# A change to a kernel

A Trainium2 kernel in raw Bass. Each change is traced through the code before it is run; then its result is given, and at the end why.

## The inputs

From the reference program:

~~~python
D_MODEL = 2048
BATCH = 1
SEQ = 256
DEPTH = 2
N_MIXERS = 3
EPS = 1e-6
Q_BLOCK = 128
MLSTM_HEADS = 8
MLSTM_DV = D_MODEL // MLSTM_HEADS
MLSTM_DQK = MLSTM_DV // 2
MLSTM_CHUNK = 128
MLSTM_CONV = 3
MLSTM_QK_CH = 2 * MLSTM_HEADS * MLSTM_DQK
MLSTM_COLS = MLSTM_QK_CH + 2 * MLSTM_HEADS * MLSTM_DV + 4 * MLSTM_HEADS
MLA_HEADS = D_MODEL // 128
MLA_NOPE = 128
MLA_ROPE = 64
MLA_DV = 128
MLA_KV_RANK = 512
ROPE_BASE = 10000.0
MLA_COLS = MLA_HEADS * (MLA_NOPE + MLA_ROPE) + MLA_KV_RANK + MLA_ROPE
DIL_GROUPS = ((128, 1), (512, 4), (2048, 16))
DIL_HEADS = D_MODEL // 256
DIL_DH = 128
DIL_COLS = len(DIL_GROUPS) * 3 * DIL_HEADS * DIL_DH
N_EXPERTS = 16
N_GROUPS = 4
EXPERTS_PER_GROUP = N_EXPERTS // N_GROUPS
TOP_K = 2
D_EXPERT = D_MODEL // 4
kernel_name = "hybrid_mlstm_mla_dilated_moe_encoder"
~~~

The reference program's inputs, by name, type and shape:

~~~text
x: float32 [1, 256, 2048]
norm_mix: float32 [2, 2048]
norm_ffn: float32 [2, 2048]
a_w_in: float32 [1, 2048, 6176]
a_conv_w: float32 [1, 3, 2048]
a_gate_b: float32 [1, 32]
a_out_norm: float32 [1, 2048]
a_w_out: float32 [1, 2048, 2048]
b_w_in: float32 [1, 2048, 3648]
b_kv_norm: float32 [1, 512]
b_w_ukv: float32 [1, 512, 4096]
b_q_norm: float32 [1, 192]
b_k_norm: float32 [1, 192]
b_w_out: float32 [1, 2048, 2048]
c_w_in: float32 [0, 2048, 9216]
c_q_norm: float32 [0, 3, 128]
c_k_norm: float32 [0, 3, 128]
c_w_out: float32 [0, 1024, 2048]
router_w: float32 [2048, 16]
router_b: float32 [16]
moe_w_gate: float32 [2, 16, 2048, 512]
moe_w_up: float32 [2, 16, 2048, 512]
moe_w_down: float32 [2, 16, 512, 2048]
~~~

## The kernel

This version passes the check below. Parts that the changes do not touch are left out, as marked.

~~~python
import concourse.bass as bass
from concourse import mybir
from contextlib import ExitStack
P = 128
D = 2048
SEQ = 256
NT = SEQ // P
DC = D // P
EPS = 1e-6
UNIT_K = 4
UNIT_C = 512
RING = 8
# ... lines 13 to 18 left out
HEADS_B = 16
# ... lines 20 to 27 left out
N_EXP = 16
# ... lines 29 to 33 left out
SLOTS = 64
# ... lines 35 to 40 left out
C_ONE = 256
C_IOTA = 384
C_MASK = 640
C_LT = 896
C_COS = 912
# ... lines 46 to 51 stand in the diff
V_KV = 112
V_ROWS = 116
V_OUT = 116
# ... lines 55 to 57 left out
U_O = U_V + 16
U_AOUT = U_O + 16
U_MOE0 = U_AOUT + 16
WIDE = 2 * RING
# ... lines 62 to 68 left out
def places():
    slots, turns, held = [], [], [0] * WIDE
# ... lines 71 to 89 left out
PLACE, TURN = places()
S_CKV = U_MOE0
S_PAIRS = S_CKV + 4
S_BOUT = S_PAIRS + 5 * (HEADS_B // 2)
# ... lines 94 to 101 left out
OUT_BANKS = (((6, 7), (0, 1), (2, 3), (0, 1)), ((6, 7), (4, 5), (1, 3), (0, 2)))
# ... lines 103 to 108 left out
    def __init__(self, eng, sem, base=0):
        self.eng, self.sem, self.base, self.n = eng, sem, base, 0
# ... lines 111 to 114 left out
def trunk(nc, w, out):
# ... lines 116 to 119 left out
    AX = mybir.AxisListType
    ds = bass.ds
    ctx = ExitStack()
    with ctx:
        def sb(name, shape, dt=f32):
            return ctx.enter_context(nc.sbuf_tensor(name, shape, dt))
        sems = {}
        def sem(name):
            if name not in sems:
                sems[name] = ctx.enter_context(nc.semaphore(name))
            return sems[name]
# ... lines 131 to 133 left out
        def at(name, offset, shape, dt=f32):
            return nc.alloc_sbuf_tensor_at(name, shape, dt, offset=offset)
        def sb(name, shape, dt=f32):
            n = 4
            for d in shape[1:]:
                n *= d
            offset, top[0] = top[0], top[0] + (n + 31) // 32 * 32
            assert top[0] <= nc.sbuf_usable_end, (name, top[0])
            return at(name, offset, shape, dt)
        X = sb("X", [P, NT, D])
        XN = sb("XN", [P, NT, D])
# ... lines 145 to 147 left out
        HI = [sb(f"HI{s}", [P, UNIT_K, UNIT_C], f32r) for s in range(2)]
# ... lines 149 to 152 left out
        ring, LO = [], []
# ... lines 154 to 160 left out
        CON = sb("CON", [P, C_ALL])
# ... lines 162 to 165 left out
        SSQ = sb("SSQ", [P, 8])
        FLAG = sb("FLAG", [P, 2], i32)
        SM = sb("SM", [P, 2, 8])
        SMA = sb("SMA", [P, 2, NT * HEADS_A])
        MPB = sb("MPB", [P, NT])
        ONES_R = sb("ONES_R", [64, P], f32r)
        RSB = sb("RSB", [P, SEQ])
# ... lines 173 to 178 stand in the diff
        ONES = CON[:, C_ONE:C_ONE + P]
        AREA_W = 13760
        area_at = top[0]
        AREA = sb("AREA", [P, AREA_W])
        WGP = [at(f"WG_{n}", area_at + 4 * a, [P, DC, P], f32r) for n, a in (("hi", 4096), ("lo", 6144))]
        WKRP = [at(f"WKR_{n}", area_at + 4 * a, [P, DC, ROPE], f32r) for n, a in (("hi", 10680), ("lo", 11704))]
        CKH = at("CKH", area_at + 4 * 11704, [P, RC, SEQ], f32r)
        CKL = at("CKL", area_at + 4 * 12728, [P, RC, SEQ], f32r)
        def carve(whole, limit, sizes):
            at_, views = 0, {}
            for name, shape in sizes:
                n = 1
                for s in shape:
                    n *= s
                v = whole[:, at_:at_ + n]
                if len(shape) == 2:
                    v = v.rearrange("p (a b) -> p a b", a=shape[0])
                if len(shape) == 3:
                    v = v.rearrange("p (a b c) -> p a b c", a=shape[0], b=shape[1])
                views[name] = v
                at_ += n
            assert at_ <= limit, at_
            return views
# ... lines 202 to 220 left out
        b_["WKR"] = AREA[:, 9656:10680].rearrange("p (c n) -> p c n", c=DC)
        b_["T4"] = AREA[:, 4608:6656].rearrange("p (a b) -> p a b", a=4)
        KRX = AREA[0:ROPE, 7424:7680]
        XNT = XNF.rearrange("p (n a b) -> p n a b", n=8, a=4)
        DIAG = a_["R"].rearrange("p (t c) -> p t c", t=NT)
        SQUARE = a_["QKT"].rearrange("p a b -> p (a b)")[:, 0:D]
        def gate_types(v, y):
# ... lines 228 to 242 stand in the diff
        def pair_slots(v):
            return v.rearrange("p (s y n) -> p s y n", s=2, y=2)
        rows_ = carve(AREA, AREA_W, [("ROWS", (P,)), ("ROWS2", (P,))])
        ROWS, ROWS2 = rows_["ROWS"], rows_["ROWS2"][0:16, :]
        def hb(p, at, shape):
            n = 1
            for s in shape:
# ... lines 250 to 265 left out
        def vec(at, n=1):
# ... lines 267 to 271 left out
        def unit_arrived(eng, u):
            eng.wait_ge(sem(f"unit_loaded_{PLACE[u]}"), 16 * TURN[u])
# ... lines 274 to 294 left out
        def stream(s):
            return s if s < S_CKV else s - S_CKV + U_CKV
# ... lines 297 to 300 left out
        def _(sp):
            used = sem("unit_used")
            def unit(u, src, i=0):
# ... lines 304 to 308 left out
                sp.dma_start(flat(slot) if len(src.shape) == 2 else slot[:, :, 0:src.shape[-1]], src)\
                    .then_inc(sem(f"unit_loaded_{PLACE[u]}"), 16)
# ... lines 311 to 326 left out
            def experts(layer, base):
# ... lines 328 to 338 left out
                def double(u, src):
                    room(u)
                    sp.dma_start(flat4(DOUBLE[PLACE[u]]), src).then_inc(sem(f"unit_loaded_{PLACE[u]}"), 16)
# ... lines 342 to 353 left out
                for k in range(2):
                    for e in range(2):
                        if k == 0:
                            room(u + 2 * e)
                        sp.dma_start(DOUBLE[PLACE[u + 2 * e]][:, k, :, :].rearrange("p k c -> p (k c)"), half(srcs[-2 + e], k))\
                            .then_inc(sem(f"unit_loaded_{PLACE[u + 2 * e + k]}"), 16)
            def small_loads():
                sp.dma_start(a_["WG"], w["a_w_in"][0].rearrange("(c p) n -> p c n", p=P)[:, :, QK_CH + 2 * D:])\
                    .then_inc(sem("wg_loaded"), 16)
                sp.dma_start(CON[:, C_TRI:C_ALL], w["consts"][:, C_TRI:C_ALL]).then_inc(sem("tables_loaded"), 16)
# ... lines 364 to 372 left out
            for t in range(NT):
                sp.dma_start(X[:, t, :], w["x"][0, t * P:(t + 1) * P, :]).then_inc(sem(f"x_loaded_{t}"), 16)
# ... lines 375 to 389 left out
            for i in range(HEADS_B // 2):
                for n in range(4):
                    unit(U_PAIRS + 5 * i + n, b_in[n][:, :, i * PAIR_Q:(i + 1) * PAIR_Q])
                if i == 0:
                    sp.wait_ge(sem("x_final"), 8)
                    sp.dma_start(b_["QG"], w["b_q_norm"].broadcast_to([P, DQ_B])).then_inc(sem("qk_gains"), 16)
                    sp.dma_start(b_["KG"], w["b_k_norm"].broadcast_to([P, DQ_B])).then_inc(sem("qk_gains"), 16)
# ... lines 397 to 401 left out
            for d in range(4):
                sp.wait_ge(sem("x_final"), 8 + 2 * d + 2)
                cols = slice(UNIT_C * d, UNIT_C * (d + 1))
                sp.dma_start(out.rearrange("b (t p) d -> p (b t) d", p=P)[:, :, cols], X[:, :, cols]).then_inc(sem("stored"), 16)
            sp.wait_ge(sem("stored"), 16 * 4)
        @block.gpsimd
        def _(pool):
            pool.dma_start(VFF[:, :, :].rearrange("p l (q k) -> p l q k", k=2 * UNIT_K),
                           w["norm_ffn"].rearrange("l (q p k) -> p l q k", p=P, k=2 * UNIT_K)).then_inc(sem("gains_loaded"), 16)
            for part in WGP:
                pool.memset(part[:, :, :].bitcast(f32), 0.0).then_inc(sem("wg_zeroed"), 1)
            pool.memset(GBC[:, :], 0.0).then_inc(sem("wg_zeroed"), 1)
            for g in range(4):
                pool.wait_ge(sem("x0_hi"), g + 1)
                o = (slice(None), slice(4 * g, 4 * g + 4), slice(0, P))
                pool.tensor_tensor(XTL[o], XNT[:, g, :, :], XTH[o], ALU.subtract).then_inc(sem("x0_low"), 1)
            for n in range(8):
                g, t = divmod(n, NT)
                pool.wait_ge(sem("xt_hi"), n + 1)
                pool.tensor_tensor(pair_slots(HTL[:, t, g, 0:4 * P]), pair_slots(a_["T"][:, t, :]),
                                   head_slots(HTH, g, slice(t * P, (t + 1) * P)), ALU.subtract).then_inc(sem("xt_ready"), 1)
            for l in range(2):
                if l:
                    for n in range(8):
# ... lines 426 to 428 left out
                        pool.tensor_tensor(XTL[o], b_["T4"][:, n % 4, :].rearrange("p (a b) -> p a b", a=4), XTH[o],
                                           ALU.subtract).then_inc(sem("xt_ready"), 1)
                    for g in range(4):
                        pool.wait_ge(sem("ot_hi"), g + 1)
                        pool.tensor_tensor(XTL[:, 4 * g:4 * g + 4, :], b_["OT"][:, 4 * g:4 * g + 4, :],
                                           XTH[:, 4 * g:4 * g + 4, :], ALU.subtract).then_inc(sem("ot_ready"), 1)
# ... lines 435 to 449 left out
        def _(pe):
            used = sem("unit_used")
# ... lines 452 to 455 left out
                last.then_inc(sem("turned"), 1)
            def three(out, l, r, first, last):
# ... lines 458 to 471 stand in the diff
            def HTP(k, t):
                g, kk = divmod(k, 4)
                return HTH[:, 2 * g + kk // 2 + 8 * (kk % 2), t * P:(t + 1) * P], HTL[:, t, g, kk * P:(kk + 1) * P]
            def CKT(k, t):
                return CKH[:, k, t * P:(t + 1) * P], CKL[:, k, t * P:(t + 1) * P]
            def router_side(l, free, before):
                def turn(b):
                    for t in range(NT):
                        pe.wait_ge(sem(free), before + 2 * b + t + 1)
# ... lines 481 to 514 left out
            for b in range(4):
                for n in range(4):
# ... lines 517 to 520 left out
                    pe.wait_ge(sem("lo_ready"), u + 1)
                    if b == 1 and n == 0:
                        pe.wait_ge(sem("roots_copied"), 1)
                    for ch in range(4):
                        if b >= 2 and n == 0:
                            pe.wait_ge(sem("qk_free"), 4 * (b - 2) + ch + 1)
                        for kk in range(UNIT_K):
                            k = UNIT_K * n + kk
                            part = [v[:, kk, ch * P:(ch + 1) * P] for v in (HI[u % 2], LO[PLACE[u]])]
# ... lines 530 to 558 left out
            for h in range(HEADS_A):
# ... lines 560 to 575 left out
                else:
                    pe.wait_ge(sem("v_free"), 2 * (D // UNIT_C))
# ... lines 578 to 598 left out
                if h % 2 == 0 and h:
                    for t in range(NT):
                        pe.wait_ge(sem("xn_ready"), h - 1 + t)
                        turn_tokens(XN, h // 2 - 1, t, 1 - t)
                for j in range(4):
                    d, c = divmod(j, 2)
                    if j >= 2:
                        pe.wait_ge(sem("intra_ready"), 4 * h + j - 1)
                    pe.matmul(PS[:, (5, 2)[j % 2], 0:DV_A + 1], a_["DT"][:, d, c * P:(c + 1) * P],
                              VA[:, c, h, 0:DV_A + 1], start=True, stop=True).then_inc(sem("intra_done"), 1)
# ... lines 609 to 615 stand in the diff
            for k in range(3):
                head_unit(k)
            pe.wait_ge(sem("intra_ready"), 4 * HEADS_A)
            pe.wait_ge(sem("inter_read"), HEADS_A)
            for t in range(NT):
                pe.wait_ge(sem("xn_ready"), 7 + t)
                turn_tokens(XN, 3, t, 2 + t)
# ... lines 623 to 638 left out
            head_unit(14)
            head_unit(15)
            turn(3)
# ... lines 642 to 654 stand in the diff
                    turn_tokens(X, g, t, N2_BANKS[g] + t)
# ... lines 656 to 665 stand in the diff
                            c = 4 * g + k
                            for t in range(NT):
                                last = pe.matmul(PS[:, bank, k * P:(k + 1) * P], XN[:, t, c * P:(c + 1) * P],
                                                 m_["SEL"][:, t, :], start=(t == 0), stop=(t == NT - 1))
                        last.then_inc(sem(m + "gathered"), 1)
# ... lines 671 to 680 left out
                def pair(m, j, arrived, slot, consumed, whole, following, prev, own, first=False):
                    def finished(mm, n):
                        if not whole:
                            mm.then_inc(consumed, 1)
                        elif n % 2:
                            mm.then_inc(consumed, 2)
                    if not first:
# ... lines 688 to 694 stand in the diff
                                    pe.wait_ge(sem(m + "xg_ready"), 4 * j + 2 * q + k + 1)
                                units = [8 * q + 4 * up + 2 * e + k for e in range(2)]
                                for n in units:
                                    arrived(n)
                                for kk in range(UNIT_K):
                                    c = 8 * q + UNIT_K * k + kk
# ... lines 701 to 737 left out
                        pe.wait_ge(sem(m + "xg_ready"), 4 * j + 8)
                    if own:
# ... lines 740 to 746 stand in the diff
                        if n % 2 == 0 or (i == PAIRS - 1 and n >= PAIR_UNITS - HALVES):
                            unit_arrived(pe, u0 + n)
                    if i == PAIRS - 1:
# ... lines 750 to 767 left out
                with pe.Else():
# ... lines 769 to 772 left out
                    pe.drain()
# ... lines 774 to 787 left out
            def q_unit(i, n):
                if n == 0 and i:
                    pe.wait_ge(sem("q_read"), 2 * i)
                token_unit(S_PAIRS + 5 * i + n, (6, 7), XTP, UNIT_K * n, n == 0, n == 3)
            def kv_unit(i):
                if i:
                    pe.wait_ge(sem("kv_read"), 2 * i)
                token_unit(S_PAIRS + 5 * i + 4, (4, 5), CKT, 0, True, True)
# ... lines 796 to 802 stand in the diff
                    pe.wait_ge(sem("o_copied"), 2 * i)
                for p in range(2):
# ... lines 805 to 902 left out
        def _(act):
            load = act.dma_start
            load(CON[:, C_ID:C_ID + P], w["consts"][:, C_ID:C_ID + P]).then_inc(sem("consts_loaded"), 16)
# ... lines 906 to 910 left out
            def high(s):
                u, n = stream(s), width(s)
                unit_arrived(act, u)
                if s >= 2:
                    act.wait_ge(sem("unit_used"), stream(s - 2) + 1)
                act.activation(HI[s % 2][:, :, 0:n], ring[PLACE[u]][:, :, 0:n], ACT.Copy).then_inc(sem("hi_ready"), 1)
# ... lines 917 to 926 left out
            for t in range(NT):
# ... lines 928 to 930 left out
                act.activation(SQUARE, X[:, t, :], ACT.Square, accum_out=SSQ[:, t:t + 1]).then_inc(sem("squares"), 1)
            act.wait_ge(sem("means"), 1)
            act.activation(SSQ[:, 4:6], SSQ[:, 2:4], ACT.Sqrt).then_inc(sem("roots"), 1)
            def sigmoid(c):
                act.wait_ge(sem("conv_done"), c + 1)
                act.activation(a_["SGC"][:, c % 2, :], a_["CT"][:, c % 2, :], ACT.Sigmoid).then_inc(sem("conv_sig"), 1)
            for u in range(2, U_V + 4):
                high(u)
                if u == 3:
                    act.wait_ge(sem("roots_spread"), 1)
                    act.activation(RSB[:, :], PS[:, 7, 0:SEQ], ACT.Copy).then_inc(sem("roots_copied"), 1)
                if u == 4:
                    act.wait_ge(sem("wg_loaded"), 16)
                    act.wait_ge(sem("wg_zeroed"), 2)
                    for y in range(2):
                        act.activation(gate_types(WGP[0], y), a_["WG"].rearrange("p c (d y h) -> p c d y h", d=2, y=2)[:, :, :, y, :],
                                       ACT.Copy).then_inc(sem("few_hi"), 1)
# ... lines 948 to 951 left out
            def v_copy(b):
                act.wait_ge(sem("unit_used"), U_V + 4 * b + 4)
                if b == 0:
                    act.wait_ge(sem("gate_rows"), 1)
                for t in range(NT):
                    act.activation(a_["VA"][:, t, 2 * b:2 * b + 2, 0:DV_A],
                                   PS[:, 2 * (b % 2) + t, :].rearrange("p (a b) -> p a b", a=2), ACT.Copy,
                                   scale=SSQ[:, 6 + t:7 + t])\
# ... lines 960 to 963 left out
            act.activation(a_["T1"][0:ROW, :], a_["T1"][0:ROW, :], ACT.Exp, scale=-1.0).then_inc(sem("gate_functions"), 1)
# ... lines 965 to 977 left out
            act.activation(RQ[0:ROW, 2, :], a_["T2"][0:ROW, :], ACT.Exp, scale=-1.0).then_inc(sem("rows_ready_act"), 1)
# ... lines 979 to 983 left out
            act.drain().then_inc(sem("o_free"), 2)
# ... lines 985 to 992 left out
            for h in range(HEADS_A):
                u = U_O + 2 * h
                act.wait_ge(sem("k_turned"), h + 1)
                for d in range(2):
                    last = act.activation(a_["KW"][:, d, :], PS[:, 2, d * P:(d + 1) * P], ACT.Copy,
                                          scale=a_["COLT"][:, 4 * d + 3, h + 32 * d:h + 32 * d + 1])
# ... lines 999 to 1003 left out
                act.activation(a_["Z"], a_["Z"], ACT.Exp, scale=-1.0).then_inc(sem("decay_ready"), 1)
# ... lines 1005 to 1009 left out
                if h % 2:
                    act.wait_ge(sem("unit_used"), u + 2)
                    if h >= 3:
                        act.wait_ge(sem("xt_ready"), h - 1)
                    for t in range(NT):
                        act.activation(a_["OGS"][:, t, :], PS[:, 6 + t, :], ACT.Sigmoid,
                                       scale=SSQ[:, 6 + t:7 + t]).then_inc(sem("o_free"), 1)
# ... lines 1017 to 1028 left out
            def squares(l, free, before, b):
                for t in range(NT):
                    act.wait_ge(sem(free), before + 2 * b + t + 1)
                    xs = (slice(None), t, slice(UNIT_C * b, UNIT_C * (b + 1)))
                    act.activation(XN[xs], X[xs], ACT.Square, accum_out=SSB[:, t, b:b + 1])\
                        .then_inc(sem("square_parts"), 1)
# ... lines 1035 to 1046 stand in the diff
                    act.wait_ge(sem("xt_tmp"), 8 + n + 1)
                    act.activation(XTH[:, 4 * g:4 * g + 4, t * P:(t + 1) * P],
                                   b_["T4"][:, n % 4, :].rearrange("p (a b) -> p a b", a=4), ACT.Copy).then_inc(sem("xt_hi"), 1)
            def experts(l, base):
                act.wait_ge(sem("logits"), l + 1)
                act.wait_ge(sem("ffn_norm"), 2 * l + 1)
# ... lines 1053 to 1062 stand in the diff
                    act.wait_ge(sem(m + "a_turned"), j + 1)
                    act.activation(m_["AT"], ps4(7), ACT.Copy).then_inc(sem(m + "at_ready"), 1)
                    for d in range(4):
# ... lines 1066 to 1073 left out
                with act.Fori(0, PAIRS) as i:
                    pair("m_", i + LAYER_PAIRS * l, lambda n: act.wait_ge(sem("unit_used"), base + PAIR_UNITS * i + n))
# ... lines 1076 to 1082 left out
                with act.Else():
                    act.drain()
                    for name, per in OVER_ACT:
                        act.sem_inc(sem("m_" + name), per * OVER_PAIRS)
# ... lines 1087 to 1100 left out
            act.activation(WKRP[0][:, :, :], b_["WKR"], ACT.Copy).then_inc(sem("few_hi"), 1)
            rooted(1)
            high(S_PAIRS)
            act.wait_ge(sem("unit_used"), U_CKV + 4)
            act.wait_ge(sem("ffn_norm"), 2)
            for t in range(NT):
                act.activation(b_["CKV"][:, t, :], PS[:, t, :], ACT.Copy, scale=RST[:, t:t + 1]).then_inc(sem("ckv_copied"), 1)
            high(S_PAIRS + 1)
            act.wait_ge(sem("krope_done"), 1)
            act.activation(KRX, PS[0:ROPE, 4, 0:SEQ], ACT.Copy).then_inc(sem("krope_copied"), 1)
            act.wait_ge(sem("ckv_means"), 1)
            act.activation(SSQ[:, 4:6], SSQ[:, 2:4], ACT.Sqrt).then_inc(sem("ckv_roots"), 1)
# ... lines 1113 to 1121 left out
            def q_copy(i):
                act.wait_ge(sem("unit_used"), U_PAIRS + 5 * i + 4)
                if i:
                    act.wait_ge(sem("qk_normed"), 2 * i)
                for t in range(NT):
                    act.activation(b_["QP"][:, t, :], PS[:, 6 + t, 0:PAIR_Q], ACT.Copy,
                                   scale=RST[:, t:t + 1]).then_inc(sem("q_read"), 1)
            def kv_copy(i):
                act.wait_ge(sem("unit_used"), U_PAIRS + 5 * i + 5)
                for t in range(NT):
                    act.activation(b_["KVP"][:, 2 * (i % 2) + t, :], PS[:, 4 + t, :], ACT.Copy).then_inc(sem("kv_read"), 1)
            def roots(i):
                act.wait_ge(sem("qk_means"), i + 1)
                act.activation(b_["RT"], b_["SS"], ACT.Sqrt).then_inc(sem("qk_roots"), 1)
            def heads_copy(i):
                for p in range(2):
                    act.wait_ge(sem("nope_turned"), 2 * i + p + 1)
                    act.activation(QKN[p], PS[:, 2 * p, :], ACT.Copy).then_inc(sem("nope_ready"), 1)
                act.wait_ge(sem("rope_turned"), i + 1)
                act.activation(QKR, PS[:, 1, :], ACT.Copy).then_inc(sem("rope_ready"), 1)
# ... lines 1142 to 1152 left out
            def o_copy(i):
                for p in range(2):
                    h = 2 * i + p
                    act.wait_ge(sem("o_done"), h + 1)
                    act.activation(b_["OT"][:, h, :], PS[:, 2 * p, 0:SEQ], ACT.Copy).then_inc(sem("o_copied"), 1)
            def out_high(g):
                act.wait_ge(sem("o_copied"), 4 * g + 4)
                act.activation(XTH[:, 4 * g:4 * g + 4, :], b_["OT"][:, 4 * g:4 * g + 4, :], ACT.Copy).then_inc(sem("ot_hi"), 1)
# ... lines 1161 to 1199 left out
            for n in range(9, 13):
                high(S_BOUT + n)
            for b in range(4):
                if b < 3:
# ... lines 1204 to 1209 stand in the diff
            tt, ts, stt, red = dve.tensor_tensor, dve.tensor_scalar, dve.scalar_tensor_tensor, dve.tensor_reduce
            dve.wait_ge(sem("vectors_turned"), 1)
# ... lines 1212 to 1214 left out
            link = Chain(dve, sem("vector_chain"))
            def low(s):
                u, n = stream(s), width(s)
                dve.wait_ge(sem("hi_ready"), s + 1)
                tt(LO[PLACE[u]][:, :, 0:n], ring[PLACE[u]][:, :, 0:n], HI[s % 2][:, :, 0:n], ALU.subtract)\
                    .then_inc(sem("lo_ready"), 1)
# ... lines 1221 to 1232 left out
            def first_low(g):
                dve.wait_ge(sem("x0_hi"), 4 + g + 1)
                o = (slice(None), slice(4 * g, 4 * g + 4), slice(P, 2 * P))
                tt(XTL[o], XNT[:, 4 + g, :, :], XTH[o], ALU.subtract).then_inc(sem("x1_low"), 1)
# ... lines 1237 to 1246 left out
            ts(SSQ[:, 2:4], SSQ[:, 0:2], 1.0 / D, EPS, ALU.mult, ALU.add).then_inc(sem("means"), 1)
# ... lines 1248 to 1251 left out
            dve.wait_ge(sem("roots"), 1)
            link(dve.reciprocal(SSQ[:, 6:8], SSQ[:, 4:6]))
            ts(DIAG[:, 0, :], IDENT, SSQ[:, 6:7], None, ALU.mult)
            ts(DIAG[:, 1, :], IDENT, SSQ[:, 7:8], None, ALU.mult).then_inc(sem("diag_ready"), 1)
            PAD, CT, SGC = a_["PAD"], a_["CT"], a_["SGC"]
            def conv(c):
                p = c % 2
                dve.wait_ge(sem("unit_used"), U_QK + 4 * (c // 4) + 4)
# ... lines 1260 to 1296 left out
            stt(T1[0:ROW, :], LF[0:ROW, :], -1.0, LF[0:ROW, :], ALU.mult, ALU.max).then_inc(sem("abs_ready"), 1)
# ... lines 1298 to 1328 left out
            dve.drain().then_inc(sem("scans_done"), 1)
# ... lines 1330 to 1332 left out
            COLT, RSEL, Z, NS, DEN = (a_[n] for n in ("COLT", "RSEL", "Z", "NS", "DEN"))
# ... lines 1334 to 1344 left out
            def scale_heads(g):
# ... lines 1346 to 1348 left out
                for t in range(NT):
                    for h in (2 * g, 2 * g + 1):
                        xb = XN[:, t, h * DV_A:(h + 1) * DV_A]
                        last = stt(xb, xb, SMA[:, 1, 8 * t + h:8 * t + h + 1],
                                   a_["OGS"][:, t, (h % 2) * DV_A:(h % 2 + 1) * DV_A], ALU.mult, ALU.mult)
                    last.then_inc(sem("xn_ready"), 1)
            def heads_turned(g, banks):
                for t in range(NT):
                    dve.wait_ge(sem("turned"), 2 * g + t + 1)
# ... lines 1358 to 1363 stand in the diff
                def col(c, q, d):
                    return COLT[:, 4 * c + q, h + 32 * d:h + 32 * d + 1]
# ... lines 1366 to 1379 left out
                tt(a_["DT"], Z, PS[:, 0:1, 0:SEQ].broadcast_to([P, 2, SEQ]), ALU.mult).then_inc(sem("dt_ready"), 1)
# ... lines 1381 to 1414 left out
                if h % 2:
                    ts(pair_sums(0, h // 2), pair_sums(0, h // 2), 1.0 / DV_A, EPS, ALU.mult, ALU.add)\
                        .then_inc(sem("head_sums"), 1)
            low(U_AOUT + 2)
            scale_heads(3)
# ... lines 1420 to 1427 stand in the diff
                for t in range(NT):
                    dve.wait_ge(sem("x_turned"), 8 * l + 2 * b + t + 1)
                    tt(XTF[l][:, 4 * b:4 * b + 4, t * P:(t + 1) * P], ps4(4 + t), vec4(gain + 4 * b), ALU.mult)\
                        .then_inc(sem("x_columns"), 1)
            def rooted(n, out):
                dve.wait_ge(sem("square_parts"), 8 * (n + 1))
                link(red(SSQ[:, 0:2], SSB[:, :, :], AX.X, ALU.add))
                ts(SSQ[:, 2:4], SSQ[:, 0:2], 1.0 / D, EPS, ALU.mult, ALU.add).then_inc(sem("means"), 1)
# ... lines 1436 to 1497 stand in the diff
                        dve.wait_ge(sem(m + "scattered"), 8 * j + 2 * d + t + 1)
                        xs = X[:, t, d * UNIT_C:(d + 1) * UNIT_C]
                        tt(xs, PS[:, 2 + t, :], xs, ALU.add).then_inc(sem(counted), 1)
# ... lines 1501 to 1509 left out
                def pair(m, j, following, prev, own, i, first):
# ... lines 1511 to 1516 left out
                    tt(m_["SIG"], PS[:, 0, :], m_["SIG"], ALU.mult).then_inc(sem(m + "a_ready"), 1)
                    dve.wait_ge(sem(m + "a_ready"), 2 * j + 1)
                    tt(m_["A"].rearrange("p (c k j) -> p c j k", c=2, k=2), PS[:, 1, :].rearrange("p (c j k) -> p c j k", c=2, k=2),
                       m_["SIG"].rearrange("p (c j k) -> p c j k", c=2, k=2), ALU.mult).then_inc(sem(m + "a_ready"), 1)
# ... lines 1521 to 1526 left out
                    for d in range(4):
                        dve.wait_ge(sem(m + "y_ready"), 4 * j + d + 1)
                        stt(YL[:, d, :], PS[:, 4 + d, :], m_["GS"], YH[:, d, :], ALU.mult, ALU.subtract)\
                            .then_inc(sem(m + "y_low"), 1)
                    if own:
                        added(m, j)
                m = "m_"
# ... lines 1534 to 1539 stand in the diff
                    pair(m, i + first, True, True, False, i, 0)
                flag = dve.value_load(FLAG[0:1, l:l + 1], min_val=0, max_val=1)
                pair(m, PAIRS - 1 + first, False, True, False, PAIRS - 1, 0)
                ends = PAIRS - 1 + first
                with dve.If(flag > 0):
                    added(m, ends)
                    dve.drain().then_inc(sem(f"over_free_{l}"), 4)
                    with dve.Fori(0, EXTRA) as q:
                        with dve.Fori(0, PAIRS) as i:
                            j = q * PAIRS + i + PAIRS + LAYER_PAIRS * l
                            first = (q + 1) * SLOTS
# ... lines 1551 to 1553 left out
                    dve.drain().then_inc(sem("x_final"), 8)
# ... lines 1555 to 1559 left out
                with dve.Else():
# ... lines 1561 to 1569 left out
                    dve.drain().then_inc(sem(m + "x_added"), 8)
# ... lines 1571 to 1596 left out
            tt(WKRP[1][:, :, :], b_["WKR"], WKRP[0][:, :, :], ALU.subtract).then_inc(sem("few_lo"), 1)
# ... lines 1598 to 1611 left out
            ts(SSQ[:, 2:4], SSQ[:, 0:2], 1.0 / RANK, EPS, ALU.mult, ALU.add).then_inc(sem("ckv_means"), 1)
# ... lines 1613 to 1615 left out
            for t in range(NT):
                ts(CKV[:, t, :], CKV[:, t, :], SSQ[:, 6 + t:7 + t], None, ALU.mult).then_inc(sem("ckv_normed"), 1)
# ... lines 1618 to 1622 left out
            for t in range(NT):
                dve.wait_ge(sem("ckt_hi"), t + 1)
                tt(CKL[:, :, t * P:(t + 1) * P], b_["T"][:, t, :].rearrange("p (a b) -> p a b", a=4),
                   CKH[:, :, t * P:(t + 1) * P], ALU.subtract).then_inc(sem("ckt_ready"), 1)
# ... lines 1627 to 1641 left out
            def k_sums(i):
# ... lines 1643 to 1650 left out
                ts(SS, SS, 1.0 / DQ_B, EPS, ALU.mult, ALU.add).then_inc(sem("qk_means"), 1)
# ... lines 1652 to 1740 left out
def constants():
    import numpy as np
    c = np.zeros((P, C_ALL), np.float32)
    p, f = np.arange(P)[:, None], np.arange(P)[None, :]
# ... lines 1745 to 1754 stand in the diff
        cos, sin = np.cos(ang), np.sin(ang)
        c[:, C_COS + t * ROPE:C_COS + (t + 1) * ROPE] = np.concatenate([cos, cos], 1)
        c[:, C_SIN + t * ROPE:C_SIN + (t + 1) * ROPE] = np.concatenate([-sin, sin], 1)
    return c
def kernel(**inputs):
    import numpy as np
# ... lines 1761 to 1770 left out
~~~

## The check

Each version is built for the chip and then run in the instruction-level simulator with its race detector on. The run must end, and the outputs must be finite and agree with the reference within bounds. A version can fail by a data race, a semaphore race, a deadlock, NaN or inf, wrong values, a read of memory that it has not written, or a refusal by the build. The simulator fills memory that was never written with NaN and refuses most reads of bytes that still belong to an earlier tile.

## Change 1, to the kernel above

~~~diff
--- before.py
+++ after.py
@@ -46,6 +46,7 @@
 C_SIN = C_COS + 2 * ROPE
 C_ALL = C_SIN + 2 * ROPE
 MASKED = 1e30
+TINY = 1.1754944e-38
 V_MIX = 0
 V_FFN = 32
 V_CONV = 64
@@ -173,6 +174,7 @@
         GBC = sb("GBC", [P, 2])
         RST = sb("RST", [P, NT])
         SSB = sb("SSB", [P, NT, D // UNIT_C])
+        TRI_R, ONE_R = (sb(f"{n}_R", [P, P], f32r) for n in ("TRI", "ONE"))
         PS = ctx.enter_context(nc.psum_tensor("PS", [P, 8, 512], f32))
         IDENT = CON[:, C_ID:C_ID + P]
         TRI = CON[:, C_TRI:C_TRI + P]
@@ -228,15 +230,16 @@
             return v.rearrange("p c (y d h) -> p c y d h", y=2, d=2)[:, :, y, :, 0:HEADS_A]
         HB = [XNF[:, 0:3072], b_["HB"]]
         SQ = XNF[:, 3072:4096]
-        m_ = carve(AREA, 9392, [
+        m_ = carve(AREA, 9104, [
             ("XT", (DC, SEQ)), ("SEL", (2, P)), ("SELG", (2, P)), ("XG", (DC, P)), ("SIG", (F,)), ("A", (F,)),
             ("AT", (FC, P)), ("GP", (NT, 2)), ("GS", (1,)),
-            ("SC", (NT, N_EXP)), ("SR", (NT, N_EXP)), ("MK", (NT, N_EXP)), ("GATE", (NT, N_EXP)),
+            ("SC", (NT, N_EXP)), ("SR", (NT, N_EXP)), ("GATE", (NT, N_EXP)),
             ("KEY", (NT, N_EXP)), ("G1", (NT * 4 * N_EXP,)), ("G2", (NT * 4 * N_EXP,)),
             ("G3", (NT * N_EXP,)), ("G4", (NT * N_EXP,)), ("G5", (NT * N_EXP,)), ("G6", (NT * N_EXP,))])
         DOUBLE[RING] = at(f"DOUBLE{RING}", area_at + 4 * 9664, [P, 2, UNIT_K, UNIT_C])
         YH, YL = (at(f"Y_{n}", area_at + 4 * a, [P, 4, UNIT_C], f32r) for n, a in (("hi", 0), ("lo", 2048)))
         SCT = at("SCT", area_at + 4 * 9392, [P, SEQ], f32r)
+        MK = at("MK", area_at + 4 * 9104, [P, NT, N_EXP], f32r)
         XTF = (XT0, m_["XT"])
         def head_slots(v, g, cols):
             return v[:, :, :].rearrange("p (y s) n -> p s y n", y=2)[:, 2 * g:2 * g + 2, :, cols]
@@ -458,14 +461,16 @@
                 pe.matmul(out, l[0], r[0], start=first, stop=False)
                 pe.matmul(out, l[0], r[1], start=False, stop=False)
                 return pe.matmul(out, l[1], r[0], start=False, stop=last)
-            def token_unit(s, banks, lhs, k0, first, last, i=0):
-                pe.wait_ge(sem("lo_ready"), s + 1 + 8 * i)
+            def token_unit(s, banks, lhs, k0, first, last, by_block=False):
+                pe.wait_ge(sem("lo_ready"), s + 1)
                 n = width(s)
-                for kk in range(UNIT_K):
-                    for t in range(NT):
-                        part = (HI[s % 2][:, kk, 0:n], LO[PLACE[stream(s)]][:, kk, 0:n])
-                        mm = three(PS[:, banks[t], 0:n], lhs(k0 + kk, t), part,
-                                   first and kk == 0, last and kk == UNIT_K - 1)
+                for a in range(UNIT_K * NT):
+                    t, kk = divmod(a, UNIT_K) if by_block else divmod(a, NT)[::-1]
+                    part = (HI[s % 2][:, kk, 0:n], LO[PLACE[stream(s)]][:, kk, 0:n])
+                    mm = three(PS[:, banks[t], 0:n], lhs(k0 + kk, t), part,
+                               first and kk == 0, last and kk == UNIT_K - 1)
+                    if by_block and a == UNIT_K - 1:
+                        mm.then_inc(sem("first_block"), 1)
                 mm.then_inc(used, 1)
             def XTP(k, t):
                 return XTH[:, k, t * P:(t + 1) * P], XTL[:, k, t * P:(t + 1) * P]
@@ -609,7 +614,7 @@
             def head_unit(k):
                 b, n = HEAD_ORDER[k]
                 chunks_ready("h", n)
-                token_unit(U_AOUT + k, OUT_BANKS[0][b], HTP, UNIT_K * n, n == 0, n == 3)
+                token_unit(U_AOUT + k, OUT_BANKS[0][b], HTP, UNIT_K * n, n == 0, n == 3, k == 15)
             turn, logits = router_side(0, "aout_free", 0)
             pe.wait_ge(sem("router_loaded"), 32)
             pe.wait_ge(sem("o_free"), 2 + HEADS_A)
@@ -642,13 +647,13 @@
             logits(3).then_inc(sem("logits"), 1)
             def route(l):
                 pe.wait_ge(sem("mask_ready"), l + 1)
-                MK = m_["MK"]
-                pe.matmul(PS[:, 1, 0:N_EXP], TRI, MK[:, 0, :], start=True, stop=True)
-                pe.matmul(PS[:, 1, N_EXP:2 * N_EXP], ONES, MK[:, 0, :], start=True, stop=False)
-                pe.matmul(PS[:, 1, N_EXP:2 * N_EXP], TRI, MK[:, 1, :], start=False, stop=True)
-                pe.matmul(PS[:, 1, 2 * N_EXP:3 * N_EXP], ONES, MK[:, 0, :], start=True, stop=False)
-                pe.matmul(PS[:, 1, 2 * N_EXP:3 * N_EXP], ONES, MK[:, 1, :], start=False, stop=True)\
+                pe.matmul(PS[:, 1, 0:N_EXP], TRI_R[:, :], MK[:, 0, :], start=True, stop=True)
+                pe.matmul(PS[:, 1, N_EXP:2 * N_EXP], ONE_R[:, :], MK[:, 0, :], start=True, stop=False)
+                pe.matmul(PS[:, 1, N_EXP:2 * N_EXP], TRI_R[:, :], MK[:, 1, :], start=False, stop=True)\
                     .then_inc(sem("positions"), 1)
+                pe.matmul(PS[:, 5, 0:N_EXP], ONE_R[:, :], MK[:, 0, :], start=True, stop=False)
+                pe.matmul(PS[:, 5, 0:N_EXP], ONE_R[:, :], MK[:, 1, :], start=False, stop=True)\
+                    .then_inc(sem("counts"), 1)
             def turn_final(g):
                 for t in range(NT):
                     pe.wait_ge(sem("x_final"), 2 * g + t + 1)
@@ -656,10 +661,12 @@
             def experts(l, base):
                 def order(n):
                     return n // 4 * 4 + 2 * (n % 2) + n // 2 % 2
-                def gather(m, j, groups=range(4)):
+                def gather(m, j, groups=range(4), first=False):
                     pe.wait_ge(sem(m + "sel_ready"), j + 1)
                     for g in groups:
                         bank = 2 + g % 2
+                        if first:
+                            pe.wait_ge(sem("xn_ffn"), 8 * l + NT * (g + 1))
                         if g >= 2:
                             pe.wait_ge(sem(m + "xg_ready"), 4 * j + g - 1)
                         for k in range(4):
@@ -688,7 +695,7 @@
                         pe.wait_ge(sem(m + "xg_ready"), 4 * j + 4)
                     for q in range(2):
                         if first:
-                            gather(m, j, (2 * q, 2 * q + 1))
+                            gather(m, j, (2 * q, 2 * q + 1), True)
                         for up in range(2):
                             for k in range(2):
                                 if first and up == 0:
@@ -740,7 +747,6 @@
                         for d in range(4):
                             scatter(m, j, d)
                 m = "m_"
-                pe.wait_ge(sem("xn_ffn"), NT * (l + 1))
                 for i in range(PAIRS):
                     u0 = base + PAIR_UNITS * i
                     def arrived(n):
@@ -796,7 +802,7 @@
             def out_unit(k):
                 b, n = OUT_ORDER[k]
                 pe.wait_ge(sem("ot_ready"), n + 1)
-                token_unit(S_BOUT + k, OUT_BANKS[1][b], XTP, UNIT_K * n, n == 0, n == 3)
+                token_unit(S_BOUT + k, OUT_BANKS[1][b], XTP, UNIT_K * n, n == 0, n == 3, k == 15)
             def turn_heads(i):
                 pe.wait_ge(sem("qk_normed"), 2 * i + 2)
                 if i:
@@ -1035,12 +1041,16 @@
             def rooted(n):
                 act.wait_ge(sem("means"), n + 2)
                 act.activation(SSQ[:, 4:6], SSQ[:, 2:4], ACT.Sqrt).then_inc(sem("roots"), 1)
+            def sigmoid_table(n):
+                act.wait_ge(sem("roots"), n + 2)
+                act.activation(GBC[:, 0:1], SSQ[:, 4:5], ACT.Sigmoid)
             for n in range(5, 16):
                 high(U_AOUT + n)
                 if n in (9, 10, 14):
                     squares(0, "aout_free", 0, (9, 10, 14).index(n))
             squares(0, "aout_free", 0, 3)
             rooted(0)
+            sigmoid_table(0)
             def final_high(g):
                 for t in range(NT):
                     n = 2 * g + t
@@ -1053,10 +1063,12 @@
                 for t in range(NT):
                     act.activation(m_["SC"][:, t, :], PS[:, 6 + t, 0:N_EXP], ACT.Sigmoid, scale=SSQ[:, 6 + t:7 + t])\
                         .then_inc(sem("scores"), 1)
-                for t in range(NT):
-                    act.activation(XN[:, t, :].rearrange("p (q k j) -> p q k j", q=2, k=2 * UNIT_K),
-                                   X[:, t, :].rearrange("p (q j k) -> p q k j", q=2, k=2 * UNIT_K), ACT.Copy,
-                                   scale=SSQ[:, 6 + t:7 + t]).then_inc(sem("xn_ffn"), 1)
+                for g in range(4):
+                    q, k = g // 2, UNIT_K * (g % 2)
+                    for t in range(NT):
+                        act.activation(XN[:, t, UNIT_C * g:UNIT_C * (g + 1)].rearrange("p (k j) -> p k j", k=UNIT_K),
+                                       X[:, t, :].rearrange("p (q j k) -> p q k j", q=2, k=2 * UNIT_K)[:, q, k:k + UNIT_K, :],
+                                       ACT.Copy, scale=SSQ[:, 6 + t:7 + t]).then_inc(sem("xn_ffn"), 1)
                 def pair(m, j, products):
                     products(16)
                     act.activation(m_["SIG"], PS[:, 0, :], ACT.Sigmoid).then_inc(sem(m + "sig"), 1)
@@ -1204,6 +1216,7 @@
                     high(S_BOUT + 13 + b)
                 squares(1, "bout_free", 0, b)
             rooted(2)
+            sigmoid_table(2)
             experts(1, U_MOE1)
         @block.vector
         def _(dve):
@@ -1358,6 +1371,8 @@
                     tt(a_["T"][:, t, :].rearrange("p (a b) -> p a b", a=4), ps4(banks[t]), vec4(V_OUT + 4 * g), ALU.mult)\
                         .then_inc(sem("xt_tmp"), 1)
             dve.tensor_copy(ONES_R[0:ROW, :], ONES[0:ROW, :])
+            dve.tensor_copy(TRI_R[:, :], TRI)
+            dve.tensor_copy(ONE_R[:, :], ONES)
             stage(0)
             low(U_O)
             for h in range(HEADS_A):
@@ -1420,8 +1435,11 @@
             low(U_AOUT + 3)
             heads_turned(3, (2, 3))
             def add(l, free, until, b):
-                dve.wait_ge(sem("unit_used"), until)
-                for t in range(NT):
+                for t in range(NT):
+                    if b == 3 and t == 0:
+                        dve.wait_ge(sem("first_block"), l + 1)
+                    else:
+                        dve.wait_ge(sem("unit_used"), until)
                     xs = X[:, t, UNIT_C * b:UNIT_C * (b + 1)]
                     tt(xs, PS[:, OUT_BANKS[l][b][t], :], xs, ALU.add).then_inc(sem(free), 1)
             def columns(l, gain, b):
@@ -1436,62 +1454,57 @@
                 dve.wait_ge(sem("roots"), n + 2)
                 dve.reciprocal(out, SSQ[:, 4:6]).then_inc(sem("ffn_norm"), 1)
             def route(l):
-                SC, SR, MK, GATE, KEY = (m_[n] for n in ("SC", "SR", "MK", "GATE", "KEY"))
-                G1, G2, G3, G4, G5, G6 = (m_[f"G{n}"] for n in range(1, 7))
+                SC, SR, GATE, KEY = (m_[n] for n in ("SC", "SR", "GATE", "KEY"))
+                G1, G2, G3, G5, G6 = (m_[f"G{n}"] for n in (1, 2, 3, 5, 6))
                 dve.wait_ge(sem("router_loaded"), 32)
                 dve.wait_ge(sem("scores"), NT * (l + 1))
                 link(tt(SR, SC, RB[:, :].unsqueeze(1).broadcast_to([P, NT, N_EXP]), ALU.add))
-                lt = CON[:, C_LT:C_LT + 16].rearrange("p (j i) -> p j i", j=4)
+                before = CON[:, C_LT:C_LT + 16].rearrange("p (j i) -> p j i", j=4)
                 grp = NT * N_GRP
                 full = [P, grp, 4, 4]
                 g1, g2 = (g.rearrange("p (g j i) -> p g j i", g=grp, j=4) for g in (G1, G2))
                 sg = SR.rearrange("p t (g e) -> p (t g) e", g=N_GRP)
                 si, sj = sg.unsqueeze(2).broadcast_to(full), sg.unsqueeze(3).broadcast_to(full)
-                tt(g1, si, sj, ALU.is_gt)
-                link(tt(g2, si, sj, ALU.is_equal))
-                link(tt(g2, g2, lt.unsqueeze(1).broadcast_to(full), ALU.mult))
-                link(tt(G1, G1, G2, ALU.add))
-                link(red(G3, G1.rearrange("p (a i) -> p a i", i=4), AX.X, ALU.add))
-                link(ts(G4, G3, 1.5, None, ALU.is_lt))
-                link(tt(G5, G4, SR.rearrange("p t e -> p (t e)"), ALU.mult))
+                link(tt(g1, si, sj, ALU.subtract))
+                link(tt(g2, g1, before.unsqueeze(1).broadcast_to(full), ALU.is_gt))
+                link(red(G3, G2.rearrange("p (a i) -> p a i", i=4), AX.X, ALU.add))
+                link(stt(G5, G3, 1.5, SR.rearrange("p t e -> p (t e)"), ALU.is_lt, ALU.mult))
                 link(red(G6[:, 0:8], G5.rearrange("p (a i) -> p a i", i=4), AX.X, ALU.add))
                 gs = G6[:, 0:8].rearrange("p (t g) -> p t g", t=NT)
                 four = [P, NT, 4, 4]
                 h1, h2 = (g[:, 0:32].rearrange("p (t j i) -> p t j i", t=NT, j=4) for g in (G1, G2))
                 gi, gj = gs.unsqueeze(2).broadcast_to(four), gs.unsqueeze(3).broadcast_to(four)
-                tt(h1, gi, gj, ALU.is_gt)
-                link(tt(h2, gi, gj, ALU.is_equal))
-                link(tt(h2, h2, lt.unsqueeze(1).broadcast_to(four), ALU.mult))
-                link(tt(h1, h1, h2, ALU.add))
-                link(red(G6[:, 8:16], G1[:, 0:32].rearrange("p (a i) -> p a i", i=4), AX.X, ALU.add))
+                link(tt(h1, gi, gj, ALU.subtract))
+                link(tt(h2, h1, before.unsqueeze(1).broadcast_to(four), ALU.is_gt))
+                link(red(G6[:, 8:16], G2[:, 0:32].rearrange("p (a i) -> p a i", i=4), AX.X, ALU.add))
                 link(ts(G6[:, 16:24], G6[:, 8:16], 0.5, None, ALU.is_lt))
-                link(tt(MK.rearrange("p t (g e) -> p (t g) e", g=4), G4.rearrange("p (g e) -> p g e", g=grp),
-                        G6[:, 16:24].unsqueeze(2).broadcast_to([P, grp, 4]), ALU.mult))
-                dve.drain().then_inc(sem("mask_ready"), 1)
-                link(tt(GATE, MK, SC, ALU.mult))
+                stt(MK[:, :, :].rearrange("p t (g e) -> p (t g) e", g=4), G3.rearrange("p (g e) -> p g e", g=grp), 1.5,
+                    G6[:, 16:24].unsqueeze(2).broadcast_to([P, grp, 4]), ALU.is_lt, ALU.mult).then_inc(sem("mask_ready"), 1)
+                dve.wait_ge(sem("mask_ready"), l + 1)
+                link(tt(GATE, MK[:, :, :], SC, ALU.mult))
                 link(red(G5[:, 0:2], GATE, AX.X, ALU.add))
                 link(dve.reciprocal(G5[:, 2:4], G5[:, 0:2]))
                 link(tt(GATE, GATE, G5[:, 2:4].unsqueeze(2).broadcast_to([P, NT, N_EXP]), ALU.mult))
                 dve.wait_ge(sem("positions"), l + 1)
                 pos = PS[:, 1, 0:NT * N_EXP].rearrange("p (t e) -> p t e", t=NT)
-                red(G5[:, 4:5], PS[:, 1, NT * N_EXP:3 * N_EXP], AX.X, ALU.max)
-                link(stt(KEY, pos, 1.0, MK, ALU.add, ALU.mult))
-                link(ts(KEY, KEY, -1.0, None, ALU.add))
+                link(stt(KEY, pos, 1.0, MK[:, :, :], ALU.add, ALU.mult))
+            def counted(l):
+                G5 = m_["G5"]
+                dve.wait_ge(sem("counts"), l + 1)
+                link(red(G5[:, 4:5], PS[:, 5, 0:N_EXP], AX.X, ALU.max))
                 ts(FLAG[:, l:l + 1], G5[:, 4:5], float(SLOTS), None, ALU.is_gt).then_inc(sem("routed"), 1)
                 dve.wait_ge(sem("routed"), l + 1)
             def experts(l):
                 SEL, SELG, KEY, GATE = m_["SEL"], m_["SELG"], m_["KEY"], m_["GATE"]
+                def chosen(out, i, first):
+                    shape = [P, NT, 2, SLOTS]
+                    slots = CON[:, ds(C_IOTA + first, SLOTS)].unsqueeze(1).unsqueeze(1).broadcast_to(shape)
+                    return tt(out.rearrange("p t (e s) -> p t e s", e=2), slots,
+                              KEY[:, :, ds(2 * i, 2)].unsqueeze(3).broadcast_to(shape), ALU.is_equal)
                 def select(m, j, i, first):
-                    for t in range(NT):
-                        for e in range(2):
-                            last = ts(SEL[:, t, SLOTS * e:SLOTS * (e + 1)], CON[:, ds(C_IOTA + first, SLOTS)],
-                                      KEY[:, t, ds(2 * i + e, 1)], None, ALU.is_equal)
-                    last.then_inc(sem(m + "sel_ready"), 1)
+                    chosen(SEL, i, first).then_inc(sem(m + "sel_ready"), 1)
                 def select_again(m, j, i, first):
-                    for t in range(NT):
-                        for e in range(2):
-                            ts(SELG[:, t, SLOTS * e:SLOTS * (e + 1)], CON[:, ds(C_IOTA + first, SLOTS)],
-                               KEY[:, t, ds(2 * i + e, 1)], None, ALU.is_equal)
+                    chosen(SELG, i, first)
                     dve.tensor_copy(m_["GP"], GATE[:, :, ds(2 * i, 2)])
                 def add_block(m, j, d, counted):
                     for t in range(NT):
@@ -1534,6 +1547,7 @@
                 first = LAYER_PAIRS * l
                 dve.wait_ge(sem("gains_loaded"), 16)
                 select(m, first, 0, 0)
+                counted(l)
                 gathered(m, first)
                 pair(m, first, True, False, False, 0, 0)
                 with dve.Fori(1, PAIRS - 1) as i:
@@ -1745,10 +1759,10 @@
     c[:, C_ID:C_ID + P] = p == f
     c[:, C_TRI:C_TRI + P] = p < f
     c[:, C_ONE:C_ONE + P] = 1.0
-    c[:, C_IOTA:C_IOTA + SEQ] = np.arange(SEQ)
+    c[:, C_IOTA:C_IOTA + SEQ] = np.arange(SEQ) + 1
     c[:, C_MASK:C_MASK + P] = np.where(p <= f, 0.0, MASKED)
     c[:, C_MASK + P:C_MASK + 2 * P] = np.where(p >= f, 0.0, MASKED)
-    c[:, C_LT:C_LT + 16] = np.array([[i < j for i in range(4)] for j in range(4)]).reshape(-1)
+    c[:, C_LT:C_LT + 16] = np.array([[-TINY if i < j else 0.0 for i in range(4)] for j in range(4)]).reshape(-1)
     inv = np.float32(10000.0) ** (-np.arange(HALF, dtype=np.float32) / HALF)
     for t in range(NT):
         ang = (np.arange(P, dtype=np.float32) + t * P)[:, None] * inv[None, :].astype(np.float32)
~~~

### Trace

1. Hunks in order, without judgement.
 - `TINY` is added. `TRI_R` and `ONE_R` are new f32r [128,128] tiles, 1024 bytes per partition in all, placed before AREA.
 - `m_` loses `MK` and its limit becomes 9104. `MK` is now an f32r tile at AREA word 9104.
 - `token_unit` loses `i` and gains `by_block`, with semaphore `first_block`. Units 15 of both layers use it.
 - PE `route` uses f32r operands. Counts move from bank 1 to bank 5, with semaphore `counts`.
 - `gather` waits on `xn_ffn` per group, and the single wait goes.
 - ACT gains `sigmoid_table`, writing GBC, and splits the XN write into four groups.
 - DVE copies TRI_R and ONE_R; `add` splits its wait.
 - DVE `route` uses difference comparisons, KEY loses its -1, `counted` is split off, and `select` becomes one `tensor_tensor`.
 - The constants IOTA and LT change.

2. Carve sum: XT 4096, SEL and SELG 512, XG 2048, and SIG, A and AT 512 each give 8192, taking F as 512 from `tt(m_["SIG"], PS[:, 0, :], ...)`. GP and GS add 5, SC/SR/GATE/KEY 128, G1 and G2 256, G3 to G6 128, for a total of 8709 ≤ 9104. MK takes 9104 to 9135, and SCT starts at 9392. No expert tile overlaps MK; WKR begins at 9656 and YL ends at 4096. The other `a_` and `b_` carves are left out. The SBUF total cannot be formed.

3. Unit order. Without `by_block`, `divmod(a, NT)[::-1]` at a = 0, 1, 2, 7 gives (t,kk) = (0,0), (1,0), (0,1), (1,3), the old order. With it, a = 0..3 is t 0, kk 0..3, and a = 4..7 is t 1. At a = 3 the matmul has stop set and raises `first_block`.
 Can DVE read the t = 0 bank while PE writes it? `OUT_BANKS[0][3]` is (0,1) and `OUT_BANKS[1][3]` is (0,2), so PE continues in bank 1 or 2 while DVE reads bank 0. The Trainium skill's TensorE page states that matmuls complete in program order, so earlier units of block 3 have landed. That unit 15 is block 3, n 3 rests on the left-out orders; `turn(3)` directly after `head_unit(15)` agrees.
 `first_block` takes one increment per layer against waits 1 and 2. For t = 1 `unit_used` is still awaited. Printed callers pass no `i`.

4. One consumer of the earlier X block: ACT `squares` waits on `free` at before+2b+t+1, raised by each `tt` in the same order. It writes XN block 3 earlier than before. Its last head readers are `turn_tokens(XN, 3, ...)`, which precede the later head units on PE and so `first_block`. This closes.

5. MK and its operands. TRI_R and ONE_R are written by DVE from CON columns in the same DMA as ONES, which the adjacent ONES_R copy already reads. Do the matmuls see them? They wait `mask_ready`, raised by a later DVE instruction; VectorE is a strict FIFO and a next operation starts after the pipe empties. The whole head loop, with many waited increments, lies between.
 MK is written as f32r by `stt(MK...)`, and both matmul operands are f32r with 0/1 values, so nothing is rounded. The removed drain is replaced by the increment on the writer itself, with `dve.wait_ge(sem("mask_ready"), l + 1)` before DVE reads MK. `YH` is already an f32r second input of an `stt`, so the dtype mix is one the engine takes here.

6. Bank 1: columns 0:16 are one finished group. Columns 16:32 start, clearing bits but not data, then accumulate TRI on the second tile. `positions` now rises at the third matmul. DVE reads bank 1 while PE writes bank 5: separate banks, so no collision.

7. Bank 5. Who used it before? `columns` reads `ps4(4 + t)`, bank 5 at t = 1, on DVE, and `mask_ready` is a later DVE increment. The logits that ACT reads are in banks 6 and 7. Who writes it next? The y products, read as `PS[:, 4 + d, :]`. Pair 0's y needs the A tile, which needs XG, which DVE makes in `gathered`, after `counted` has waited `counts` and linked its reduction. So the read precedes the write. PE raises `counts` without waiting for anything DVE does after `mask_ready`, so no cycle forms. `routed` comes later than before, but `select` raises `sel_ready` before it and so PE gathering is not blocked.

8. Group comparisons. For i < j the old test was si > sj or si = sj; the new one is si−sj > −TINY. A zero difference passes. Unequal scores of ordinary size differ by far more than TINY, so a negative difference fails. For i ≥ j the threshold is 0, the strict test. The table is indexed [j][i], matching `(j i)`. Each step is linked: G2 is reduced before `h2` overwrites it, and G1 is read before `h1` does. `(G3 < 1.5) * SR` equals the old G4·SR, and the mask repeats it from G3. All views have at most three free dimensions, as the old `full` operands had.

9. KEY and slots. KEY is (pos+1)·MK: 0 when not chosen, else position+1. IOTA holds 1..256, so `ds(C_IOTA + first, 64)` holds first+1..first+64. Token position 0 matches slot 0, 63 matches slot 63, and 0 never matches. For overflow, first = 64 matches positions 64 to 127.
 `chosen` views SEL [128,2,(2,64)]; KEY broadcasts over slots and IOTA over t and e. SEL index t, 64e+s is as before. KEY's write is linked before the read, and both inputs start at partition 0. At i = 7 columns 14:16 stay inside 16. No other printed line uses IOTA or KEY.

10. XN groups. For g = 3: q = 1, k = 4, destination columns 1536:2048, blocks 12..15, source X viewed [q, k 4:8, j 128]. The old layout q·1024+k·128+j gives the same addresses. Eight increments per layer; gather g waits 8l+2(g+1): layer 0 gives 2, 4, 6, 8 and layer 1 gives 10 to 16. Only the first pair's gather waits. Later gathers follow it in PE order.
 Could DVE add into X while ACT still reads it for group 3? The addition waits `scattered`, which follows pair 0's fourth gather and therefore count 8. Closed. Whether a left-out line waits on the old count cannot be seen.

11. `sigmoid_table`: input SSQ[:,4:5] is written by `rooted(n)`, whose increment makes `roots` n+2, exactly the awaited value. Later writers of that column printed are ACT's own, each behind an ACT wait on DVE (`means` or `ckv_means`). The output is GBC column 0, zeroed by Pool and named for gate biases; its uses are in left-out lines, and every printed mixer-A stage precedes the call. A write on the second call is the same engine's own, behind its wait for `roots` n+2, which a later ACT `Sqrt` than the first write raises. SC's sigmoid later reads SSQ[:,6:8], untouched here.

12. Weighing: no printed line gives a fault. The riskiest new access is PE's count write into bank 5 between the column reads and pair 0's y products; `mask_ready` before it and `counted` ahead of `gathered` after it close it. What remains is uncertainty over the left-out layouts, SBUF headroom and GBC uses. The forecast is a pass.

Verdict before the run: it passes the check (chance of passing: 82 in 100).

### Result

The version passed the check. It also gave the right result on a Trainium2 chip.

## Why change 1 passed

A near version failed with a data race:

~~~text
PsumBankConflict: PSUM bank conflict (core 0): DVE READ(PS) and the earlier PE WRITE(PS) both use PSUM bank 1, partitions 0-31, and nothing orders them: the earlier instruction is PE instruction #2225 and engine DVE is only synchronized with PE instructions through #2223.
Prior Instruction I-3747 :  PE Matmult out=[dt.float32@PS_set+544:[[4096, 128], [1, 16]]] in=[dt.float32r@MK_115_set+16:[[32, 128], [1, 16]], dt.float32r@ONE_R_98_set:[[128, 128], [1, 128]]] start_tensor_calc=False stop_tensor_calc=True tile_size=(128, 128) tile_position=(0, 0)  update:S[counts]++1
[cut]
~~~

From that version to this one:

~~~diff
--- before.py
+++ after.py
@@ -652,6 +652,6 @@
                 pe.matmul(PS[:, 1, N_EXP:2 * N_EXP], TRI_R[:, :], MK[:, 1, :], start=False, stop=True)\
                     .then_inc(sem("positions"), 1)
-                pe.matmul(PS[:, 1, 2 * N_EXP:3 * N_EXP], ONE_R[:, :], MK[:, 0, :], start=True, stop=False)
-                pe.matmul(PS[:, 1, 2 * N_EXP:3 * N_EXP], ONE_R[:, :], MK[:, 1, :], start=False, stop=True)\
+                pe.matmul(PS[:, 5, 0:N_EXP], ONE_R[:, :], MK[:, 0, :], start=True, stop=False)
+                pe.matmul(PS[:, 5, 0:N_EXP], ONE_R[:, :], MK[:, 1, :], start=False, stop=True)\
                     .then_inc(sem("counts"), 1)
             def turn_final(g):
@@ -1492,5 +1492,5 @@
                 G5 = m_["G5"]
                 dve.wait_ge(sem("counts"), l + 1)
-                link(red(G5[:, 4:5], PS[:, 1, 2 * N_EXP:3 * N_EXP], AX.X, ALU.max))
+                link(red(G5[:, 4:5], PS[:, 5, 0:N_EXP], AX.X, ALU.max))
                 ts(FLAG[:, l:l + 1], G5[:, 4:5], float(SLOTS), None, ALU.is_gt).then_inc(sem("routed"), 1)
                 dve.wait_ge(sem("routed"), l + 1)
~~~

The change raises `positions` at the third matmul and leaves the two count matmuls after it. From that increment DVE may run `link(stt(KEY, pos, 1.0, MK[:, :, :], ALU.add, ALU.mult))`, which reads bank 1, while PE is still writing counts. What keeps this right is `pe.matmul(PS[:, 5, 0:N_EXP], ONE_R[:, :], MK[:, 0, :], start=True, stop=False)`: the counts go to bank 5.

The near version kept them in bank 1, columns 32:48. Its message shows that: `PS_set+544` is 512 + 32. DVE was synchronized only through #2223, and the conflicting write is #2225, which updates `counts`. The reader is likely the KEY `stt`; the reduction in `counted` waits `counts` and would be ordered. Disjoint columns do not help: by the message, and by the Trainium skill's PSUM page, what must not meet is two engines in one bank and quadrant. The page says a chip raises `PSUM_COLLISION`; that was not run.

Bank 5 is free for the counts. `columns` reads it before `mask_ready`, and `counted(l)` finishes before `gathered(m, first)`, on which pair 0's y products depend.

The trace in hindsight. The forecast was right. Step 6 decided it, with "separate banks, so no collision"; step 7 closed the earlier and later users of bank 5. One false step: step 5, "a next operation starts after the pipe empties". The VectorE page says a next operation that is not held starts earlier, and that the drain is no data-visibility fence. The waited increments of the head loop carry that closure. Step 3 rested on the left-out unit order, step 7 on the left-out body of `gathered`, and step 11 on left-out uses of GBC. The result settles the SBUF headroom and, for this run, those layouts and orders.

To carry over. When a completion increment is moved to an earlier matmul so that another engine may read sooner, check which PSUM bank the matmuls after it write; disjoint columns of the bank being read are not enough.
